# A change to a kernel

A Trainium2 kernel in Tile for eight cores. Each change is traced through the code before it is run; then its result is given, and at the end why.

## The inputs

From the reference program:

~~~python
D_MODEL = 1024
BATCH = 1
SEQ = 512
DEPTH = 1
HEAD_DIM = 64
MIX_WIDTH = D_MODEL
GROUP_WIDTH = MIX_WIDTH // 4
CONV_WIDTH = 3
POOL_WINDOWS = (2, 4, 8, 16)
POOL_GROUP = GROUP_WIDTH // len(POOL_WINDOWS)
DSA_HEADS = GROUP_WIDTH // HEAD_DIM
IDX_HEADS = 8
IDX_DIM = 64
DSA_TOPK_MAX = 256
MOBA_HEADS = GROUP_WIDTH // HEAD_DIM
MOBA_BLOCK = 256
MOBA_TOPB_MAX = 3
REL_BUCKETS = 32
REL_MAX_DIST = 128
N_ATTN_HEADS = DSA_HEADS + MOBA_HEADS
D_FF = -(-8 * D_MODEL // (3 * 256)) * 256
PLE_DIM = 256
Q_BLOCK = 128
MOBA_Q_BLOCK = 64
RMS_EPS = 1e-6
SPLIT_SIZES = (GROUP_WIDTH, GROUP_WIDTH, GROUP_WIDTH,
               GROUP_WIDTH,
               GROUP_WIDTH, GROUP_WIDTH, GROUP_WIDTH, IDX_HEADS * IDX_DIM, IDX_DIM, IDX_HEADS,
               GROUP_WIDTH, GROUP_WIDTH, GROUP_WIDTH)
IN_COLS = sum(SPLIT_SIZES)
kernel_name = "hybrid_conv_pool_dsa_moba_trunk"
_drawn_inputs = setup_float32
def setup_float32(seed: int = 0) -> dict:
    key = jax.random.key(0)
    ks = jax.random.split(key, 20)
    f32 = jnp.float32
    def nrm(k, shape, scale):
        return jax.random.normal(k, shape, f32) * scale
    def gain(k, shape):
        return 1.0 + 0.05 * jax.random.normal(k, shape, f32)
    return {
        "x": nrm(ks[0], (BATCH, SEQ, D_MODEL), 1.0),
        "p": nrm(ks[1], (DEPTH, BATCH, SEQ, PLE_DIM), 1.0),
        "rel_bias": nrm(ks[2], (N_ATTN_HEADS, REL_BUCKETS), 0.5),
        "g_mix_pre": gain(ks[3], (DEPTH, D_MODEL)),
        "w_in": nrm(ks[4], (DEPTH, D_MODEL, IN_COLS), D_MODEL ** -0.5),
        "conv_w": nrm(ks[5], (DEPTH, CONV_WIDTH, GROUP_WIDTH), CONV_WIDTH ** -0.5),
        "pool_w": nrm(ks[6], (DEPTH, len(POOL_WINDOWS), POOL_GROUP, POOL_GROUP), POOL_GROUP ** -0.5),
        "pool_scale": gain(ks[7], (DEPTH, GROUP_WIDTH)),
        "w_out": nrm(ks[8], (DEPTH, MIX_WIDTH, D_MODEL), MIX_WIDTH ** -0.5),
        "g_mix_post": gain(ks[9], (DEPTH, D_MODEL)),
        "g_ffn_pre": gain(ks[10], (DEPTH, D_MODEL)),
        "w_gate_up": nrm(ks[11], (DEPTH, D_MODEL, 2 * D_FF), D_MODEL ** -0.5),
        "w_down": nrm(ks[12], (DEPTH, D_FF, D_MODEL), D_FF ** -0.5),
        "g_ffn_post": gain(ks[13], (DEPTH, D_MODEL)),
        "g_ple": gain(ks[14], (DEPTH, D_MODEL)),
        "w_ple_gate": nrm(ks[15], (DEPTH, D_MODEL, D_MODEL), D_MODEL ** -0.5),
        "w_ple_proj": nrm(ks[16], (DEPTH, PLE_DIM, D_MODEL), PLE_DIM ** -0.5),
    }
def setup_float32(seed=0):
    import zlib
    import numpy as np
    out = dict(_drawn_inputs(seed))
    spreads = {}
    factors = {'g_ple': 23.858}
    for name, (base, spread) in spreads.items():
        noise = np.random.default_rng([zlib.crc32(name.encode()), seed]).standard_normal(out[name].shape)
        drawn = base * np.exp(spread * noise) if base else spread * noise
        out[name] = __import__('jax').numpy.asarray(drawn.astype(out[name].dtype))
    for name, factor in factors.items():
        out[name] = (out[name] * factor).astype(out[name].dtype)
    return out
def setup_inputs():
    return {k: jnp.asarray(v).astype(jnp.bfloat16) for k, v in setup_float32(0).items()}
~~~

## The kernel

This version passes the check below.

~~~python
import math
import ml_dtypes
import numpy as np
import concourse.bass as bass
from concourse import mybir
from concourse.replica_groups import get_cc_xor_peer_info
F32 = mybir.dt.float32
BF = mybir.dt.bfloat16
I32 = mybir.dt.int32
ALU = mybir.AluOpType
AF = mybir.ActivationFunctionType
AX = mybir.AxisListType.X
GRP = [list(range(8))]
NEG = -1.0e30
EPS = 1e-6
def input_shard_spec():
    return {}
def _bucket(n):
    n = np.maximum(n, 0)
    nf = np.maximum(n, 1).astype(np.float32)
    large = 16 + (np.log(nf / np.float32(16)) / np.float32(math.log(8.0)) * np.float32(16)).astype(np.int32)
    return np.where(n < 16, n, np.minimum(large, 31))
def _consts():
    bf = ml_dtypes.bfloat16
    c = {}
    i = np.arange(1024)
    d = 511 - i
    oh = np.zeros((33, 1024), np.float32)
    oh[_bucket(d), i] = 1.0
    oh[:, d < 0] = 0.0
    oh[32, d < 0] = NEG
    c["oh"] = oh.astype(bf)
    e64 = np.eye(64, dtype=np.float32)
    z = np.zeros((64, 64), np.float32)
    j64 = e64[::-1]
    j2 = np.block([[j64, z], [z, j64]])
    e0 = np.block([[e64, e64], [z, z]])
    e1 = np.block([[z, z], [e64, e64]])
    st = np.concatenate([e64, e64], 0)
    c["mats"] = np.concatenate([j2, e0, e1, st], 1).astype(bf)
    cm = np.zeros((8, 128, 256), np.float32)
    for h in range(2):
        s = 2 * np.arange(256) + h
        for k in range(8):
            t = 64 * k + np.arange(64)
            cm[k, 64 * h:64 * h + 64] = np.where(s[None] <= t[:, None], 1e-30, NEG)
    c["cm"] = cm.reshape(1024, 256).astype(bf)
    ic = np.zeros((8, 128, 2, 64), np.float32)
    for k in range(8):
        t = 64 * k + np.arange(64)
        for g, w in enumerate((2, 4, 8, 16)):
            ic[k, (g % 2) * 64:(g % 2) * 64 + 64, g // 2] = 1.0 / np.minimum(t + 1, w)
    c["ic"] = ic.reshape(1024, 128)
    return c
def kernel(tc, ins, outs):
    nc = tc.nc
    with (
        tc.sbuf_pool(name="sb", bufs=1) as P,
        tc.sbuf_pool(name="wk", bufs=2) as W,
        tc.psum_pool(name="ps", bufs=1) as PS,
        tc.tile_pool(name="dr", bufs=1, space=bass.MemoryType.DRAM) as DR,
        tc.manual_schedule(),
    ):
        _body(tc, nc, ins, outs[0], P, W, PS, DR)
def _body(tc, nc, ins, out, P, W, PS, DR):
    consts = {k: nc.inline_tensor(v, name="k_" + k) for k, v in _consts().items()}
    V, S, G, T = nc.vector, nc.scalar, nc.gpsimd, nc.tensor
    x, w_in = ins["x"][0], ins["w_in"][0]
    def bank(i, name, dt=F32):
        return PS.tile([128, 512 if dt == F32 else 1024], dt, name=name, tag=f"b{i}")
    def sb(name, shape, dt=BF, tag=None):
        return P.tile(shape, dt, name=name, tag=tag or name)
    def after(dma, inst):
        tc.add_manual_dep(dma.ins, inst.ins.name,
                          mybir.DependencyInfo(mybir.DependencyClass.Sync, mybir.DependencyReason.DATA),
                          reason="hold the load back")
    gpr = sb("gpr", [8, 128])
    S.dma_start(out=gpr[:], in_=ins["g_mix_pre"][0].rearrange("(k p) -> k p", p=128))
    relb = sb("relb", [8, 32])
    S.dma_start(out=relb[:], in_=ins["rel_bias"][:, :])
    oh = sb("oh", [33, 1024])
    S.dma_start(out=oh[:], in_=consts["oh"][:, :])
    S.preload_act_table_set("natural_log_exp_and_others")
    wkd = w_in.rearrange("(k p) f -> p k f", p=128)
    xa = sb("xa", [128, 4, 1024], tag="big0")
    for j in range(4):
        nc.sync.dma_start(out=xa[:, j, :], in_=x[128 * j:128 * j + 128, :])
    wik = sb("wik", [128, 8, 72])
    nc.sync.dma_start(out=wik[:], in_=wkd[:, :, 2304:2376])
    wiq = sb("wiq", [128, 8, 512], tag="big1")
    for q in range(4):
        nc.sync.dma_start(out=wiq[:, 2 * q:2 * q + 2], in_=wkd[:, 2 * q:2 * q + 2, 1792:2304])
    pid = nc.sync.partition_id()
    cm = sb("cm", [128, 256])
    nc.sync.dma_start(out=cm[:], in_=consts["cm"][bass.ds(pid * 128, 128), :])
    ones = sb("ones", [128, 128])
    G.memset(ones[:], 1.0)
    idt = sb("idt", [128, 128])
    G.affine_select(out=idt[:], in_=ones[:], pattern=[[-1, 128]], compare_op=ALU.is_equal, fill=0.0, base=0,
                    channel_multiplier=1)
    ident = idt[:]
    onesf = sb("onesf", [128, 128], F32)
    G.memset(onesf[:], 32.0)
    nhalf = sb("nhalf", [128, 1], F32)
    G.memset(nhalf[:], -0.5)
    qs = sb("qs", [128, 1], F32)
    G.memset(qs[:], 1.0)
    G.memset(qs[0:64], 0.125)
    zwin = sb("zwin", [128, 8, 80])
    G.memset(zwin[:, 0, 0:16], 0.0)
    eps = sb("eps", [128, 1], F32)
    G.memset(eps[:], EPS)
    ext = sb("ext", [128, 129], F32)
    G.memset(ext[:, 0:1], 3.0e38)
    bext = sb("bext", [128, 129], F32)
    G.memset(bext[:, 0:1], 3.0e38)
    relT = sb("relT", [33, 8])
    G.memset(relT[32:33, :], 1.0)
    blk = sb("blk", [128, 128])
    G.memset(blk[:], 0.0)
    for h in range(2):
        G.memset(blk[64 * h:64 * h + 64, 64 * h:64 * h + 64], 1.0)
    code = sb("code", [128, 256], I32)
    for h in range(2):
        G.iota(code[64 * h:64 * h + 64, :], pattern=[[-2, 256]], base=511 - h, channel_multiplier=0)
    gpid = G.partition_id()
    def warm(i, n):
        w = bank(i, "warm")
        for _ in range(n):
            T.matmul(w[:, 0:128], lhsT=ones[:], rhs=ones[:], start=True, stop=True)
    tpid = T.partition_id()
    own = bass.ds(tpid * 64, 64)
    warm(7, 18)
    pg = bank(4, "pg", BF)
    T.transpose(pg[:, 0:8], gpr[:], ident[0:8, 0:8])
    gp = sb("gp", [128, 8], F32)
    V.tensor_copy(out=gp[:], in_=pg[:, 0:8])
    prl = bank(6, "prl", BF)
    T.transpose(prl[0:32, 0:8], relb[:], ident[0:8, 0:8])
    S.copy(out=relT[0:32, :], in_=prl[0:32, 0:8])
    ss = sb("ss", [128, 4], F32)
    rs = sb("rs", [128, 4], F32)
    rsx = sb("rsx", [128, 4], F32)
    junk = sb("junk", [128, 1024])
    junk2 = sb("junk2", [128, 1024])
    xg = sb("xg", [128, 8, 512])
    pik = bank(5, "pik")
    PXB = ((0, 0, 0, 0, 1, 1, 2, 2), (3, 3, 3, 3, 4, 4, 7, 7))
    PXO = (0, 1, 2, 3, 0, 1, 0, 1)
    px = {}
    def sumsq(j, eng):
        if eng is V:
            V.scalar_tensor_tensor(out=junk2[:], in0=xa[:, j, :], scalar=1.0, in1=xa[:, j, :], op0=ALU.mult,
                                   op1=ALU.mult, accum_out=ss[:, j:j + 1])
        else:
            S.activation(out=junk[:], in_=xa[:, j, :], func=AF.Square, accum_out=ss[:, j:j + 1])
        G.tensor_scalar(out=ss[:, j:j + 1], in0=ss[:, j:j + 1], scalar1=1024 * EPS, scalar2=None, op0=ALU.add)
        G.tensor_tensor(out=rs[:, j:j + 1], in0=ss[:, j:j + 1], in1=nhalf[:], op=ALU.pow)
        G.tensor_scalar(out=rsx[:, j:j + 1], in0=rs[:, j:j + 1], scalar1=32.0, scalar2=None, op0=ALU.mult)
    def pxs(h, k):
        b = PXB[h][k]
        if b not in px:
            px[b] = bank(b, f"pxt{b}", BF)
        return px[b], 256 * PXO[k]
    def turn(j):
        for k in range(8):
            t, o = pxs(j // 2, k)
            o += 128 * (j % 2)
            T.transpose(t[:, o:o + 128], xa[:, j, 128 * k:128 * k + 128], ident)
    def evac(h):
        for k in range(8):
            t, o = pxs(h, k)
            src, o = t[:, o:o + 256], xg[:, k, 256 * h:256 * h + 256]
            if k < 6:
                V.tensor_scalar(out=o, in0=src, scalar1=gp[:, k:k + 1], scalar2=None, op0=ALU.mult)
            else:
                S.activation(out=o, in_=src, func=AF.Identity, scale=gp[:, k:k + 1])
    def ikmm(h):
        sl = slice(256 * h, 256 * h + 256)
        for k in range(8):
            T.matmul(pik[0:72, sl], lhsT=wik[:, k, 0:72], rhs=xg[:, k, sl], start=k == 0, stop=k == 7,
                     skip_group_check=True)
    def rbc(j):
        dg = sb(f"dg{j}", [128, 128], F32)
        V.tensor_scalar(out=dg[:], in0=ident, scalar1=rs[:, j:j + 1], scalar2=None, op0=ALU.mult)
        T.matmul(prs[:, 128 * j:128 * j + 128], lhsT=onesf[:], rhs=dg[:], start=True, stop=True)
    turn(0)
    sumsq(0, V)
    turn(1)
    sumsq(1, S)
    sumsq(2, S)
    pb = bank(6, "pb")
    for h in range(2):
        T.matmul(pb[64 * h:64 * h + 8, :], lhsT=relT[:], rhs=oh[:, 512 * h:512 * h + 512], start=True, stop=True)
    evac(0)
    turn(2)
    turn(3)
    ikmm(0)
    sumsq(3, S)
    evac(1)
    piq = [bank(2, "piqa"), bank(1, "piqb")]
    for k in range(8):
        T.matmul(pik[0:72, 256:512], lhsT=wik[:, k, 0:72], rhs=xg[:, k, 256:512], start=k == 0, stop=k == 7,
                 skip_group_check=True)
    bvs = sb("bvs", [8, 1024])
    for h in range(2):
        S.copy(out=bvs[:, 512 * h:512 * h + 512], in_=pb[64 * h:64 * h + 8, :])
    ikf = sb("ikf", [72, 512], F32)
    S.copy(out=ikf[:], in_=pik[0:72, :])
    iwT = sb("iwT", [8, 64])
    G.tensor_copy(out=iwT[:], in_=ikf[64:72, bass.ds(gpid * 64, 64)])
    prs = bank(0, "prs")
    for j in range(4):
        rbc(j)
    for k in range(8):
        for m in range(4):
            T.matmul(piq[m // 2][:, 64 * (m % 2):64 * (m % 2) + 64], lhsT=wiq[:, k, 128 * m:128 * m + 128],
                     rhs=xg[:, k, own], start=k == 0 and m % 2 == 0, stop=k == 7, skip_group_check=True)
    pwt = bank(3, "pwt", BF)
    T.transpose(pwt[0:64, 0:8], iwT[:], ident[0:8, 0:8])
    iw = sb("iw", [128, 8], F32)
    S.copy(out=iw[0:64], in_=pwt[0:64, 0:8])
    S.copy(out=iw[64:128], in_=pwt[0:64, 0:8])
    D = sb("D", [128, 4, 64])
    for h in range(2):
        sl = slice(64 * h, 64 * h + 64)
        G.tensor_tensor(out=D[sl], in0=idt[sl, sl].unsqueeze(1).to_broadcast([64, 4, 64]),
                        in1=iw[sl, h::2].unsqueeze(2).to_broadcast([64, 4, 64]), op=ALU.mult)
    warm(7, 4)
    ik = sb("ik", [64, 512])
    V.tensor_tensor(out=ik[:].rearrange("p (h i) -> p i h", h=2), in0=ikf[0:64].rearrange("p (i h) -> p i h", h=2),
                    in1=prs[0:64].rearrange("p (i h) -> p i h", h=2), op=ALU.mult)
    iq = [sb(f"iq{h}", [64, 4, 64]) for h in range(2)]
    for h in range(2):
        sl = slice(64 * h, 64 * h + 64)
        S.copy(out=iq[h][:, 0:2].rearrange("p m f -> p (m f)"), in_=piq[0][sl, 0:128])
        V.tensor_copy(out=iq[h][:, 2:4].rearrange("p m f -> p (m f)"), in_=piq[1][sl, 0:128])
    rB = sb("rB", [128, 512], F32)
    S.copy(out=rB[:], in_=prs[:])
    bvd = DR.tile([8, 1024], BF, name="bvd")
    hoff = pid * 64 + (pid >= 4) * 1096
    wqkv = sb("wqkv", [128, 8, 3, 64])
    for j in range(3):
        nc.sync.dma_start(out=wqkv[:, :, j, :], in_=wkd[:, :, bass.ds(hoff + 1024 + 256 * j, 64)])
    wz = sb("wz", [128, 8, 128])
    nc.sync.dma_start(out=wz[:], in_=wkd[:, :, bass.ds(pid * 128, 128)])
    mats = sb("mats", [128, 448])
    nc.sync.dma_start(out=mats[:], in_=consts["mats"][:, :])
    J2, E0, E1, st2 = mats[:, 0:128], mats[:, 128:256], mats[:, 256:384], mats[:, 384:448]
    xo = sb("xo", [64, 1024])
    nc.sync.dma_start(out=xo[:], in_=x[bass.ds(pid * 64, 64), :])
    ic = sb("ic", [128, 2, 64], F32)
    nc.sync.dma_start(out=ic[:].rearrange("p a b -> p (a b)"), in_=consts["ic"][bass.ds(pid * 128, 128), :])
    pown = sb("pown", [64, 256])
    nc.sync.dma_start(out=pown[:], in_=ins["p"][0, 0, bass.ds(pid * 64, 64), :])
    wo = sb("wo", [128, 8, 1024])
    wod = ins["w_out"][0].rearrange("(k p) f -> p k f", p=128)
    vecs = sb("vecs", [40, 128])
    for n, g in enumerate(("g_mix_post", "g_ffn_pre", "g_ffn_post", "g_ple")):
        nc.sync.dma_start(out=vecs[8 * n:8 * n + 8], in_=ins[g][0].rearrange("(k p) -> k p", p=128))
    nc.sync.dma_start(out=vecs[32:34], in_=ins["pool_scale"][0].rearrange("(k p) -> k p", p=128))
    nc.sync.dma_start(out=vecs[34:40], in_=ins["conv_w"][0].rearrange("w (k p) -> (w k) p", p=128))
    pw = sb("pw", [128, 2, 64])
    for h in range(2):
        nc.sync.dma_start(out=pw[64 * h:64 * h + 64], in_=ins["pool_w"][0].rearrange("(j g) c d -> g c j d", g=2)[h])
    nc.sync.dma_start(out=bvd[:], in_=bvs[:])
    wpp = sb("wpp", [128, 2, 1024])
    nc.sync.dma_start(out=wpp[:], in_=ins["w_ple_proj"][0].rearrange("(k p) f -> p k f", p=128))
    hb = sb("hb", [128, 4, 512])
    bap = bvd[:]
    for h in range(2):
        nc.sync.dma_start(out=hb[64 * h:64 * h + 64],
                          in_=bass.AP(bap.tensor, bap.offset + h * 1024 + 448 - pid * 64,
                                      [[1, 64], [2048, 4], [1, 512]]))
    psc = bank(3, "psc")
    T.matmul(psc[:, 0:256], lhsT=ident, rhs=cm[:], start=True, stop=False, skip_group_check=True)
    rls = []
    for m in range(4):
        rl = sb(f"rl{m}", [128, 512])
        for n, (i, a, b) in enumerate((((4, 0, 512),), ((7, 0, 512),), ((6, 0, 512),), ((1, 0, 256), (2, 256, 512)))[m]):
            pl = bank(i, "pl")
            for h in range(2):
                T.matmul(pl[64 * h:64 * h + 64, 0:b - a], lhsT=iq[h][:, m, :], rhs=ik[:, a:b], start=True, stop=True)
            if (m + n) % 2:
                V.tensor_scalar(out=rl[:, a:b], in0=pl[:, 0:b - a], scalar1=0.0, scalar2=None, op0=ALU.max)
            else:
                S.activation(out=rl[:, a:b], in_=pl[:, 0:b - a], func=AF.Relu)
        rls.append(rl)
    pqk = bank(5, "pqk")
    def qkmm(ks):
        for k in ks:
            T.matmul(pqk[:], lhsT=wqkv[:, k, 0:2, :], rhs=xg[:, k, :], start=k == 0, stop=k == 7)
    qkmm(range(0, 1))
    for m in range(4):
        for h in range(2):
            T.matmul(psc[64 * h:64 * h + 64, 0:256], lhsT=D[:, m, :], rhs=rls[m][:, 256 * h:256 * h + 256],
                     start=False, stop=m == 3, skip_group_check=True)
    sc = sb("sc", [128, 256], F32)
    V.scalar_tensor_tensor(out=sc[:].bitcast(I32), in0=psc[:, 0:256].bitcast(I32), scalar=-512, in1=code[:],
                           op0=ALU.bitwise_and, op1=ALU.bitwise_or)
    wrk = sb("wrk", [128, 256], F32)
    bq = sb("bq", [128, 1], F32)
    def topk(rounds, replace=True):
        for r in rounds:
            cur = sc if r == 0 else wrk
            V.max(out=ext[:, 1 + 8 * r:9 + 8 * r], in_=cur[:])
            if replace:
                V.match_replace(out=wrk[:], in_to_replace=ext[:, 1 + 8 * r:9 + 8 * r], in_values=cur[:],
                                imm_value=-3.0e38)
    kall = sb("kall", [64, 8, 512])
    qall = sb("qall", [64, 8, 64])
    vall = sb("vall", [128, 8, 4, 64])
    zr = sb("zr", [128, 8, 80])
    with tc.collective(replica_groups=GRP, shared_outs=[qall[:], kall[:], vall[:], zr[:]], sems=4) as cc:
        qkmm(range(1, 8))
        topk(range(0, 2))
        qk = sb("qk", [128, 512])
        V.scalar_tensor_tensor(out=qk[:], in0=pqk[:], scalar=qs[:], in1=rB[:], op0=ALU.mult, op1=ALU.mult)
        cc.remote_dma_broadcast_einops(kall[:], qk[64:128, :], remote_sem=cc.sems[0], repeat="R p f -> S p R f")
        cc.remote_dma_broadcast_einops(qall[:], qk[0:64, :].rearrange("p (s f) -> p s f", s=8),
                                       remote_sem=cc.sems[1], rearrange="R p S f -> S p R f")
        pv = bank(3, "pv")
        for j in range(4):
            for k in range(8):
                T.matmul(pv[:, 64 * j:64 * j + 64], lhsT=xg[:, k, 128 * j:128 * j + 128], rhs=wqkv[:, k, 2, :],
                         start=k == 0, stop=k == 7)
        vv = sb("vv", [128, 4, 64])
        for j in range(4):
            vev = S.activation(out=vv[:, j], in_=pv[:, 64 * j:64 * j + 64], func=AF.Identity, scale=rsx[:, j:j + 1])
        cc.remote_dma_broadcast_einops(vall[:], vv[:], remote_sem=cc.sems[2], repeat="R p j f -> S p R j f")
        def logits(a, p, last):
            T.matmul(a[:], lhsT=J2, rhs=hb[:, p, :], start=True, stop=False, skip_group_check=True)
            for h in range(2):
                T.matmul(a[64 * h:64 * h + 64, :], lhsT=qall[:, 2 * p + h, :], rhs=kall[:, 2 * p + h, :],
                         start=False, stop=last, skip_group_check=True)
            return a
        ppo = bank(3, "ppo", BF)
        for k in range(2):
            T.transpose(ppo[:, 64 * k:64 * k + 64], pown[:, 128 * k:128 * k + 128], ident[0:64, 0:64])
        poT = sb("poT", [128, 2, 64])
        S.copy(out=poT[:].rearrange("p k f -> p (k f)"), in_=ppo[:, 0:128])
        pvc = bank(0, "pvc", BF)
        T.transpose(pvc[:, 0:40], vecs[:], ident[0:40, 0:40])
        gv = sb("gv", [128, 40], F32)
        S.copy(out=gv[:], in_=pvc[:, 0:40])
        pxo2 = bank(7, "pxo2", BF)
        for k in range(8):
            T.transpose(pxo2[:, 64 * k:64 * k + 64], xo[:, 128 * k:128 * k + 128], ident[0:64, 0:64])
        xoT = sb("xoT", [128, 8, 64])
        S.copy(out=xoT[:], in_=pxo2[:, 0:512].rearrange("p (k f) -> p k f", k=8))
        cc.wait_inc(cc.sems[0], 16, acquire=[kall[:]])
        cc.wait_inc(cc.sems[1], 16, acquire=[qall[:]])
        a2 = logits(bank(4, "att"), 2, True)
        a3 = logits(bank(1, "att"), 3, True)
        pz = bank(2, "pz")
        for k in range(8):
            T.matmul(pz[:], lhsT=wz[:, k, :], rhs=xg[:, k, :], start=k == 0, stop=k == 7)
        zf = sb("zf", [128, 512], F32)
        S.copy(out=zf[:], in_=pz[:])
        G.tensor_tensor(out=zwin[:, :, 16:80], in0=zf[:].rearrange("p (s f) -> p s f", s=8),
                        in1=rB[:].rearrange("p (s f) -> p s f", s=8), op=ALU.mult)
        zev = G.tensor_copy(out=zwin[:, 1:8, 0:16], in_=zwin[:, 0:7, 64:80])
        cc.remote_dma_broadcast_einops(zr[:], zwin[:], remote_sem=cc.sems[3], rearrange="R p S f -> S p R f")
        ppw = bank(2, "ppw")
        for k in range(2):
            for h in range(2):
                T.matmul(ppw[64 * h:64 * h + 64, :], lhsT=poT[:, k, :], rhs=wpp[:, k, 512 * h:512 * h + 512],
                         start=k == 0, stop=k == 1, skip_group_check=True)
        pwh = sb("pwh", [128, 512])
        att = [logits(bank(5, "att"), 0, False), logits(bank(6, "att"), 1, False)]
        cc.wait_inc(cc.sems[2], 16, acquire=[vall[:]])
        cc.wait_inc(cc.sems[3], 16, acquire=[zr[:]])
    for q, g in ((3, vev), (1, zev), (0, None), (2, None)):
        d = nc.sync.dma_start(out=wo[:, 2 * q:2 * q + 2], in_=wod[:, 2 * q:2 * q + 2])
        if g is not None:
            after(d, g)
    wgu = sb("wgu", [128, 2, 8, 352])
    gud = ins["w_gate_up"][0].rearrange("(k p) f -> p k f", p=128)
    for q in range(2):
        for h in range(2):
            nc.sync.dma_start(out=wgu[:, h, 4 * q:4 * q + 4],
                              in_=gud[:, 4 * q:4 * q + 4, bass.ds(pid * 352 + 2816 * h, 352)])
    wdn = sb("wdn", [128, 3, 1024])
    wdd = ins["w_down"][0]
    nc.sync.dma_start(out=wdn[:, 0:2], in_=wdd[bass.ds(pid * 352, 256), :].rearrange("(k p) f -> p k f", p=128))
    nc.sync.dma_start(out=wdn[0:96, 2], in_=wdd[bass.ds(pid * 352 + 256, 96), :])
    def gB(n, a=0, b=8):
        return gv[:, 8 * n + a:8 * n + b].unsqueeze(2).to_broadcast([128, b - a, 64])
    yT = sb("yT", [128, 8, 64])
    st = {}
    def soft1(p, a):
        mx = W.tile([128, 1], F32, name="mx")
        V.tensor_reduce(out=mx[:], in_=a[:], axis=AX, op=ALU.max, negate=True)
        pr = W.tile([128, 512], BF, name="pr")
        sm = W.tile([128, 1], F32, name="sm")
        S.activation(out=pr[:], in_=a[:], func=AF.Exp, bias=mx[:], accum_out=sm[:])
        st[p] = pr, sm
    def av1(p, i):
        pt = bank(i, "pt", BF)
        for t in range(4):
            T.transpose(pt[:, 128 * t:128 * t + 128], st[p][0][:, 128 * t:128 * t + 128], ident)
        st[p] += (pt,)
    def cp(p, eng=None):
        ptb = W.tile([128, 4, 2, 64], BF, name="ptb")
        o = ptb[:].rearrange("p a b c -> p (a b c)")
        pt = st[p][3]
        if eng is V:
            V.tensor_copy(out=o, in_=pt[:, 0:512])
        else:
            S.copy(out=o, in_=pt[:, 0:512])
        st[p] += (ptb,)
    def inv_v(p):
        rc = W.tile([128, 1], F32, name="rc")
        V.reciprocal(out=rc[:], in_=st[p][1][:])
        sr = W.tile([128, 64], BF, name="sr")
        V.tensor_scalar(out=sr[:], in0=st2, scalar1=rc[:], scalar2=None, op0=ALU.mult)
        st[p] += (sr,)
    def inv_p(p, i):
        pc = bank(i, "pc")
        T.matmul(pc[:, 0:64], lhsT=blk[:], rhs=st[p][2][:], start=True, stop=True)
        rcb = W.tile([128, 64], F32, name="rcb")
        S.copy(out=rcb[:], in_=pc[:, 0:64])
        st[p] += (rcb,)
    def av2(p, i):
        ptb, rcb = st[p][4:]
        po = bank(i, "po")
        for t in range(4):
            for h in range(2):
                T.matmul(po[64 * h:64 * h + 64, 0:64], lhsT=vall[:, 2 * p + h, t, :], rhs=ptb[:, t, h, :],
                         start=t == 0, stop=t == 3, skip_group_check=True)
        V.tensor_tensor(out=yT[:, 4 + p, :], in0=po[:, 0:64], in1=rcb[:], op=ALU.mult)
    zh = sb("zh", [128, 2, 80], F32)
    G.tensor_tensor(out=zh[:], in0=zr[:, 2:4, :], in1=zr[:, 0:2, :], op=ALU.mult)
    s2 = sb("s2", [128, 2, 80], F32)
    G.tensor_tensor(out=s2[:, :, 1:80], in0=zr[:, 6:8, 1:80], in1=zr[:, 6:8, 0:79], op=ALU.add)
    s4 = sb("s4", [128, 2, 80], F32)
    G.tensor_tensor(out=s4[:, :, 3:80], in0=s2[:, :, 3:80], in1=s2[:, :, 1:78], op=ALU.add)
    s8 = sb("s8", [128, 80], F32)
    G.tensor_tensor(out=s8[:, 7:80], in0=s4[:, 1, 7:80], in1=s4[:, 1, 3:76], op=ALU.add)
    s16 = sb("s16", [128, 80], F32)
    G.tensor_tensor(out=s16[:, 15:80], in0=s8[:, 15:80], in1=s8[:, 7:72], op=ALU.add)
    pd = sb("pd", [128, 2, 64], F32)
    for g, s in enumerate((s2[:, 0, :], s4[:, 0, :], s8[:], s16[:])):
        sl = slice(64 * (g % 2), 64 * (g % 2) + 64)
        G.tensor_tensor(out=pd[sl, g // 2, :], in0=s[sl, 16:80], in1=ic[sl, g // 2, :], op=ALU.mult)
    pdb = sb("pdb", [128, 2, 64])
    G.tensor_tensor(out=pdb[:], in0=pd[:], in1=zr[:, 6:8, 16:80], op=ALU.subtract)
    def taps():
        for w in range(3):
            t = sb(f"ct{w}", [128, 2, 64], F32)
            for k in range(2):
                S.activation(out=t[:, k], in_=zh[:, k, 14 + w:78 + w], func=AF.Identity,
                             scale=gv[:, 34 + 2 * w + k:35 + 2 * w + k])
            ct.append(t)
        G.tensor_tensor(out=ct[0][:], in0=ct[0][:], in1=ct[1][:], op=ALU.add)
        G.tensor_tensor(out=ct[0][:], in0=ct[0][:], in1=ct[2][:], op=ALU.add)
        G.tensor_tensor(out=yT[:, 0:2, :], in0=ct[0][:], in1=zr[:, 4:6, 16:80], op=ALU.mult)
    ct = []
    topk(range(2, 6))
    soft1(2, a2)
    topk([6])
    soft1(3, a3)
    topk([7, 8, 9])
    xog = sb("xog", [128, 8, 64])
    G.tensor_tensor(out=xog[:], in0=xoT[:], in1=gB(1), op=ALU.mult)
    gg = sb("gg", [128, 16], F32)
    G.tensor_tensor(out=gg[:, 0:8], in0=gv[:, 0:8], in1=gv[:, 8:16], op=ALU.mult)
    G.tensor_tensor(out=gg[:, 8:16], in0=gv[:, 16:24], in1=gv[:, 24:32], op=ALU.mult)
    V.tensor_copy(out=bq[0:64], in_=ext[64:128, 41:42])
    V.tensor_copy(out=bq[64:128], in_=ext[0:64, 41:42])
    topk([10], False)
    flag = sb("flag", [128, 1])
    V.tensor_tensor(out=flag[:], in0=ext[:, 88:89], in1=bq[:], op=ALU.is_gt)
    ls, rc, dg, pt = {}, {}, {}, {}
    for p in (2, 3):
        ls[p] = W.tile([128, 1], F32, name="ls")
        S.activation(out=ls[p][:], in_=st[p][1][:], func=AF.Ln)
    for p in (2, 3):
        rc[p] = W.tile([128, 1], F32, name="rcm")
        S.activation(out=rc[p][:], in_=ls[p][:], func=AF.Exp, scale=-1.0)
    for p in (2, 3):
        dg[p] = W.tile([128, 128], BF, name="dgm")
        S.activation(out=dg[p][:], in_=ident, func=AF.Identity, scale=rc[p][:])
    S.mul(out=pwh[:], in_=ppw[:], mul=0.5)
    for p in (2, 3):
        pt[p] = bank(4 if p == 2 else 1, "pt")
        for t in range(4):
            T.matmul(pt[p][:, 128 * t:128 * t + 128], lhsT=st[p][0][:, 128 * t:128 * t + 128], rhs=dg[p][:], start=True,
                     stop=True)
        ptb = W.tile([128, 4, 2, 64], BF, name="ptb")
        S.copy(out=ptb[:].rearrange("p a b c -> p (a b c)"), in_=pt[p][:])
        st[p] += (ptb,)
    for p in (2, 3):
        po = bank(4 if p == 2 else 1, "po")
        for t in range(4):
            for h in range(2):
                T.matmul(po[64 * h:64 * h + 64, 0:64], lhsT=vall[:, 2 * p + h, t, :], rhs=st[p][2][:, t, h, :],
                         start=t == 0, stop=t == 3, skip_group_check=True)
        S.copy(out=yT[:, 4 + p, :], in_=po[:, 0:64])
    pmx = bank(7, "pmx")
    def wout(kt, start, stop):
        for m in range(8):
            T.matmul(pmx[:, 64 * m:64 * m + 64], lhsT=wo[:, kt, 128 * m:128 * m + 128], rhs=yT[:, kt, :],
                     start=start and m == 0, stop=stop, skip_group_check=True)
    wout(6, True, False)
    wout(7, False, False)
    warm(3, 8)
    cnt = sb("cnt", [1, 1], I32)
    pfl = bank(3, "pfl")
    T.matmul(pfl[0:1, 0:1], lhsT=flag[:], rhs=ones[:, 0:1], start=True, stop=True)
    S.copy(out=cnt[:], in_=pfl[0:1, 0:1])
    taps()
    thr = sb("thr", [128, 1], F32)
    mneg = sb("mneg", [128, 256])
    def merge(lo):
        n = 129 - 2 * lo
        V.tensor_copy(out=bext[0:64, max(lo, 1):lo + n], in_=ext[64:128, max(lo, 1):lo + n])
        V.tensor_copy(out=bext[64:128, max(lo, 1):lo + n], in_=ext[0:64, max(lo, 1):lo + n])
        mn = W.tile([128, 129], F32, name="mn")
        bx = bext[:]
        V.tensor_tensor(out=mn[:, 0:n], in0=ext[:, lo:lo + n],
                        in1=bass.AP(bx.tensor, bx.offset + 128 - lo, [list(bx.ap[0]), [-1, n]]), op=ALU.min)
        V.tensor_reduce(out=thr[:], in_=mn[:, 0:n], axis=AX, op=ALU.max)
        V.tensor_scalar(out=mneg[:], in0=sc[:], scalar1=thr[:], scalar2=NEG, op0=ALU.is_lt, op1=ALU.mult)
        for p in (0, 1):
            T.matmul(att[p][:, 0::2], lhsT=E0, rhs=mneg[:], start=False, stop=True, skip_group_check=True)
            T.matmul(att[p][:, 1::2], lhsT=E1, rhs=mneg[:], start=False, stop=True, skip_group_check=True)
    merge(40)
    more = nc.values_load(cnt[:], engines=[mybir.EngineType.DVE, mybir.EngineType.PE], min_val=0, max_val=128,
                          skip_runtime_bounds_check_because="a count of flags on 128 partitions")
    with tc.If(more > 0):
        for r in range(10, 15):
            V.match_replace(out=wrk[:], in_to_replace=ext[:, 1 + 8 * r:9 + 8 * r], in_values=wrk[:], imm_value=-3.0e38)
            V.max(out=ext[:, 9 + 8 * r:17 + 8 * r], in_=wrk[:])
        for p in (0, 1):
            logits(att[p], p, False)
        merge(0)
    soft1(0, att[0])
    soft1(1, att[1])
    def ggB(n):
        return gg[:, 8 * n:8 * n + 8].unsqueeze(2).to_broadcast([128, 8, 64])
    inv_v(0)
    av1(0, 0)
    cp(0, V)
    inv_p(0, 2)
    inv_v(1)
    av1(1, 1)
    cp(1)
    av2(0, 0)
    inv_p(1, 4)
    pp = bank(3, "pp")
    for j in range(2):
        for h in range(2):
            sl = slice(64 * h, 64 * h + 64)
            T.matmul(pp[sl, 64 * j:64 * j + 64], lhsT=pw[sl, j, :], rhs=pdb[sl, j, :], start=True, stop=True)
    av2(1, 1)
    for j in range(2):
        V.tensor_scalar(out=yT[:, 2 + j, :], in0=pp[:, 64 * j:64 * j + 64], scalar1=gv[:, 32 + j:33 + j], scalar2=None,
                        op0=ALU.mult)
    for kt in (2, 3):
        wout(kt, False, False)
    for kt in (0, 1):
        wout(kt, False, False)
    wout(4, False, False)
    wout(5, False, True)
    def rstd_mm(sq, i):
        pn = bank(i, "pn")
        for m in range(8):
            T.matmul(pn[:, 0:64], lhsT=ones[:], rhs=sq[:, m, :], start=m == 0, stop=m == 7)
        return pn
    def rstd_fin(pn, name):
        ln = W.tile([128, 64], F32, name="ln")
        S.activation(out=ln[:], in_=pn[:, 0:64], func=AF.Ln, scale=1.0 / 1024, bias=eps[:])
        rb = sb(name, [128, 64])
        S.activation(out=rb[:], in_=ln[:], func=AF.Exp, scale=-0.5)
        return rb[:].unsqueeze(1).to_broadcast([128, 8, 64])
    wC = sb("wC", [128, 8, 128])
    G.tensor_copy(out=wC[:, :, 0:96], in_=wgu[:, 0, :, 256:352])
    G.tensor_copy(out=wC[:, :, 96:128], in_=wgu[:, 1, :, 320:352])
    CH = ((0, 2), (2, 8))
    x1g = [sb(f"x1g{i}", [128, b - a, 64]) for i, (a, b) in enumerate(CH)]
    hall = [sb(f"hall{i}", [128, 8, b - a, 64]) for i, (a, b) in enumerate(CH)]
    hr = sb("hr", [128, 8, 64])
    with tc.collective(replica_groups=GRP, shared_outs=[h[:] for h in hall] + [hr[:]], sems=3) as cc:
        mix = pmx[:].rearrange("p (m f) -> p m f", m=8)
        sq = sb("sq1", [128, 8, 64])
        for h in range(2):
            S.activation(out=sq[:, 4 * h:4 * h + 4], in_=mix[:, 4 * h:4 * h + 4], func=AF.Square)
        rb = rstd_fin(rstd_mm(sq, 2), "r1")
        u = sb("u1", [128, 8, 64])
        V.tensor_tensor(out=u[:], in0=mix, in1=ggB(0), op=ALU.mult)
        warm(3, 30)
        for i, (a, b) in enumerate(CH):
            V.tensor_tensor(out=u[:, a:b], in0=u[:, a:b], in1=rb[:, a:b], op=ALU.mult)
            V.tensor_tensor(out=x1g[i][:], in0=u[:, a:b], in1=xog[:, a:b], op=ALU.add)
            cc.remote_dma_broadcast_einops(hall[i][:], x1g[i][:], remote_sem=cc.sems[i], repeat="R p k f -> S p R k f")
        t1 = sb("t1a", [128, 8, 64])
        V.tensor_tensor(out=t1[:], in0=mix, in1=gB(0), op=ALU.mult)
        V.tensor_tensor(out=t1[:], in0=t1[:], in1=rb, op=ALU.mult)
        x1 = sb("x1", [128, 8, 64])
        V.tensor_tensor(out=x1[:], in0=t1[:], in1=xoT[:], op=ALU.add)
        sq = sb("sq2", [128, 8, 64])
        S.activation(out=sq[:], in_=x1[:], func=AF.Square)
        cc.wait_inc(cc.sems[0], 16, acquire=[hall[0][:]])
        hid = sb("hid", [128, 3, 512])
        NM = (128, 128, 96)
        pC, pD = bank(0, "pC"), bank(1, "pD")
        pgu = [(bank(2 * m + 2, f"pgt{m}"), bank(2 * m + 3, f"put{m}")) for m in range(2)]
        def rest(i):
            a, b = CH[i]
            for k in range(a, b):
                T.matmul(pC[:], lhsT=wC[:, k, :], rhs=hall[i][:, :, k - a, :], start=k == 0, stop=k == 7,
                         skip_group_check=True)
            for k in range(a, b):
                for h in range(2):
                    T.matmul(pD[64 * h:64 * h + 64, 0:256], lhsT=wgu[:, 1, k, 256:320],
                             rhs=hall[i][:, 4 * h:4 * h + 4, k - a, :], start=k == 0, stop=k == 7,
                             skip_group_check=True)
        def gateup(m, i):
            a, b = CH[i]
            for h in range(2):
                for k in range(a, b):
                    T.matmul(pgu[m][h][:], lhsT=wgu[:, h, k, 128 * m:128 * m + 128],
                             rhs=hall[i][:, :, k - a, :], start=k == 0, stop=k == 7, skip_group_check=True)
        rest(0)
        gateup(0, 0)
        rb2 = rstd_fin(rstd_mm(sq, 6), "r2")
        S.preload_act_table(AF.Tanh)
        gateup(1, 0)
        cc.remote_dma_broadcast_einops(hr[:], rb2[:, 0], remote_sem=cc.sems[2], repeat="R p f -> S p R f")
        cc.wait_inc(cc.sems[1], 16, acquire=[hall[1][:]])
        cc.wait_inc(cc.sems[2], 16, acquire=[hr[:]])
    rest(1)
    for m in range(2):
        gateup(m, 1)
    hold = None
    hrf = hr[:].rearrange("p r f -> p (r f)")
    for m, n, pg_ in ((2, 96, pC), (0, 128, pgu[0][0]), (1, 128, pgu[1][0])):
        ga = W.tile([128, 512], F32, name="ga")
        V.tensor_tensor(out=ga[0:n], in0=pg_[0:n, :], in1=hrf[0:n], op=ALU.mult)
        th = W.tile([128, 512], BF, name="th")
        t = S.activation(out=th[0:n], in_=ga[0:n], func=AF.Tanh, scale=0.5)
        hold = hold or t
        gr = W.tile([128, 512], BF, name="gr")
        V.tensor_tensor(out=gr[0:n], in0=ga[0:n], in1=hrf[0:n], op=ALU.mult)
        ta = W.tile([128, 512], BF, name="ta")
        V.scalar_tensor_tensor(out=ta[0:n], in0=th[0:n], scalar=1.0, in1=gr[0:n], op0=ALU.add, op1=ALU.mult)
        for r, t, up in (((slice(0, 64), slice(0, 256), pD[0:64, 0:256]), (slice(0, 64), slice(256, 512), pD[64:128, 0:256]),
                          (slice(64, 96), slice(0, 512), pC[96:128, :])) if m == 2 else
                         ((slice(0, 128), slice(0, 512), pgu[m][1][:]),)):
            V.scalar_tensor_tensor(out=hid[r, m, t], in0=ta[r, t], scalar=0.5, in1=up, op0=ALU.mult, op1=ALU.mult)
    x1c = sb("x1c", [128, 8, 64])
    G.tensor_tensor(out=x1c[:], in0=x1[:], in1=gB(3), op=ALU.mult)
    pgd = ins["w_ple_gate"][0].rearrange("(k p) f -> p k f", p=128)
    wpg = [sb(f"wpg{q}", [128, 4, 1024], tag=f"big{q}") for q in range(2)]
    for q in range(4):
        d = nc.sync.dma_start(out=wpg[q // 2][:, 2 * (q % 2):2 * (q % 2) + 2], in_=pgd[:, 2 * q:2 * q + 2])
        if q == 0:
            after(d, hold)
    S.preload_act_table_set("natural_log_exp_and_others")
    MC = ((0, 3), (3, 5), (5, 7), (7, 8))
    fp = [sb(f"fp{c}", [128, 8, b - a, 64]) for c, (a, b) in enumerate(MC)]
    fr = [sb(f"fr{c}", [128, 8, b - a, 64]) for c, (a, b) in enumerate(MC)]
    pfs = [bank(6, "pfsa"), bank(5, "pfsb")]
    with tc.collective(replica_groups=GRP, shared_outs=[f[:] for f in fr], sems=4) as cc:
        pf = {}
        def down(m, kts):
            if m not in pf:
                pf[m] = bank((7, 0, 1, 2, 3, 7, 0, 1)[m], "pf")
            for kt in kts:
                n = NM[kt]
                T.matmul(pf[m][:], lhsT=wdn[0:n, kt, 128 * m:128 * m + 128], rhs=hid[0:n, kt, :], start=kt == 2,
                         stop=kt == 1)
        def fev(m):
            c = [i for i, (a, b) in enumerate(MC) if a <= m < b][0]
            o = fp[c][:, :, m - MC[c][0], :]
            src = pf[m][:].rearrange("p (s f) -> p s f", s=8)
            if m % 2:
                S.copy(out=o, in_=src)
            else:
                V.tensor_copy(out=o, in_=src)
            if m + 1 == MC[c][1]:
                cc.remote_dma_broadcast_einops(fr[c][:], fp[c][:], remote_sem=cc.sems[c],
                                               rearrange="R p S m f -> S p R m f")
        for m in range(5):
            down(m, (2, 0))
        for m in range(5):
            down(m, (1,))
            fev(m)
        for m in range(5, 8):
            down(m, (2, 0, 1))
            fev(m)
        for c, (a, b) in enumerate(MC):
            cc.wait_inc(cc.sems[c], 16, acquire=[fr[c][:]])
    for c, (a, b) in enumerate(MC):
        for r in range(8):
            o = 64 * (a % 5)
            T.matmul(pfs[c // 2][:, o:o + 64 * (b - a)], lhsT=ident, rhs=fr[c][:, r], start=r == 0,
                     stop=r == 7)
    sq = sb("sq4", [128, 8, 64])
    u, t1 = sb("u2", [128, 8, 64]), sb("t1b", [128, 8, 64])
    for p, (a, b) in enumerate(((0, 5), (5, 8))):
        f = pfs[p][:, 0:64 * (b - a)].rearrange("p (m f) -> p m f", f=64)
        S.activation(out=sq[:, a:b], in_=f, func=AF.Square)
        V.tensor_tensor(out=u[:, a:b], in0=f, in1=gg[:, 8 + a:8 + b].unsqueeze(2).to_broadcast([128, b - a, 64]),
                        op=ALU.mult)
        V.tensor_tensor(out=t1[:, a:b], in0=f, in1=gB(2, a, b), op=ALU.mult)
    rb = rstd_fin(rstd_mm(sq, 4), "r3")
    S.preload_act_table(AF.Tanh)
    warm(7, 26)
    V.tensor_tensor(out=t1[:], in0=t1[:], in1=rb, op=ALU.mult)
    V.tensor_tensor(out=u[:], in0=u[:], in1=rb, op=ALU.mult)
    x2 = sb("x2", [128, 8, 64])
    V.tensor_tensor(out=x2[:], in0=t1[:], in1=x1[:], op=ALU.add)
    h3 = sb("h3", [128, 8, 64])
    V.tensor_tensor(out=h3[:], in0=u[:], in1=x1c[:], op=ALU.add)
    sq3 = sb("sq3", [128, 8, 64])
    S.activation(out=sq3[:], in_=x2[:], func=AF.Square)
    pn3 = bank(3, "pn3")
    px2 = bank(4, "px2")
    ms3 = sb("ms3", [128, 1], F32)
    r3 = sb("r3", [128, 1], F32)
    def rows():
        for k in range(8):
            for h in range(2):
                T.matmul(pn3[64 * h:64 * h + 64, 0:1], lhsT=sq3[:, k, :], rhs=ones[:, 0:1], start=k == 0, stop=k == 7,
                         skip_group_check=True)
        V.tensor_scalar(out=ms3[:], in0=pn3[:, 0:1], scalar1=4.0 / 1024, scalar2=4 * EPS, op0=ALU.mult, op1=ALU.add)
        G.tensor_tensor(out=r3[:], in0=ms3[:], in1=nhalf[:], op=ALU.pow)
        for m in range(8):
            h = m // 4
            T.matmul(px2[64 * h:64 * h + 64, 128 * (m % 4):128 * (m % 4) + 128], lhsT=x2[:, m, :], rhs=ident,
                     start=True, stop=True)
    fin = [sb(f"fin{c}", [128, 256]) for c in range(2)]
    fall = [sb(f"fall{c}", [128, 8, 256]) for c in range(2)]
    for c in range(2):
        G.memset(fall[c][:], 0.0)
    od = out[0].rearrange("(r p) (h c f) -> c h p r f", p=64, h=2, c=2)
    with tc.collective(replica_groups=GRP, shared_outs=[f[:] for f in fall], sems=2) as cc:
        for c in range(2):
            sl = slice(256 * c, 256 * c + 256)
            pgl = bank(c, "pgl")
            for k in range(8):
                for h in range(2):
                    T.matmul(pgl[64 * h:64 * h + 64, 0:256], lhsT=h3[:, k, :],
                             rhs=wpg[k // 4][:, k % 4, 512 * h + 256 * c:512 * h + 256 * c + 256],
                             start=k == 0, stop=k == 7, skip_group_check=True)
                if c == 0 and k == 4:
                    rows()
            tg = W.tile([128, 256], BF, name="tg")
            S.activation(out=tg[:], in_=pgl[:, 0:256], func=AF.Tanh, scale=r3[:])
            gpw = W.tile([128, 256], F32, name="gpw")
            V.scalar_tensor_tensor(out=gpw[:], in0=tg[:], scalar=1.0, in1=pwh[:, sl], op0=ALU.add, op1=ALU.mult)
            V.tensor_tensor(out=fin[c][:], in0=gpw[:], in1=px2[:, sl], op=ALU.add)
        nc.sync.dma_start(out=od[0, 0][:, 0], in_=fin[0][0:64])
        nc.sync.dma_start(out=od[0, 1][:, 0], in_=fin[0][64:128])
        for arm in tc.SwitchCoreId([mybir.EngineType.Pool], n=128):
            me = arm.logical % 8
            if me == 0:
                cc.wait_entry_barrier(synchronizes=[f[:] for f in fall])
            for c in range(2):
                if me:
                    to = get_cc_xor_peer_info(arm.logical, me)
                    cc.remote_dma(fall[c][:, me], fin[c][:], remote_sem=cc.sems[c], pid=to.peer_pid,
                                  routing_id=to.peer_routing_id, dma_engine_mask=to.peer_dma_mask)
                else:
                    n = sum(get_cc_xor_peer_info(arm.logical + r, r).peer_dma_mask.bit_count() for r in range(1, 8))
                    cc.wait_inc(cc.sems[c], n, acquire=[fall[c][:]])
    nc.sync.dma_start(out=od[0, 0][:, 1:8], in_=fall[0][0:64, 1:8])
    nc.scalar.dma_start(out=od[0, 1][:, 1:8], in_=fall[0][64:128, 1:8])
    nc.sync.dma_start(out=od[1, 0][:, 1:8], in_=fall[1][0:64, 1:8])
    nc.scalar.dma_start(out=od[1, 1][:, 1:8], in_=fall[1][64:128, 1:8])
    nc.sync.dma_start(out=od[1, 0][:, 0], in_=fin[1][0:64])
    nc.scalar.dma_start(out=od[1, 1][:, 0], in_=fin[1][64:128])
~~~

## The check

Each version is built for the chip and then run in the instruction-level simulator with its race detector on. The run must end, and the outputs must be finite and agree with the reference within bounds. A version can fail by a data race, a semaphore race, a deadlock, NaN or inf, wrong values, a read of memory that it has not written, or a refusal by the build. The simulator fills memory that was never written with NaN and refuses most reads of bytes that still belong to an earlier tile. Tile gives a tile its slot at its first write; tiles of one tag take their slots in the order in which the code first writes them, while other ready work may be reordered; a deadlock over slots is found when the kernel is built.

## Change 1, to the kernel above

~~~diff
--- before.py
+++ after.py
@@ -244,15 +244,23 @@
         nc.sync.dma_start(out=wqkv[:, :, j, :], in_=wkd[:, :, bass.ds(hoff + 1024 + 256 * j, 64)])
     wz = sb("wz", [128, 8, 128])
     nc.sync.dma_start(out=wz[:], in_=wkd[:, :, bass.ds(pid * 128, 128)])
+    nc.sync.dma_start(out=bvd[:], in_=bvs[:])
     mats = sb("mats", [128, 448])
     nc.sync.dma_start(out=mats[:], in_=consts["mats"][:, :])
     J2, E0, E1, st2 = mats[:, 0:128], mats[:, 128:256], mats[:, 256:384], mats[:, 384:448]
     xo = sb("xo", [64, 1024])
     nc.sync.dma_start(out=xo[:], in_=x[bass.ds(pid * 64, 64), :])
+    hb = sb("hb", [128, 4, 512])
+    bap = bvd[:]
+    for h in range(2):
+        nc.sync.dma_start(out=hb[64 * h:64 * h + 64],
+                          in_=bass.AP(bap.tensor, bap.offset + h * 1024 + 448 - pid * 64,
+                                      [[1, 64], [2048, 4], [1, 512]]))
     ic = sb("ic", [128, 2, 64], F32)
     nc.sync.dma_start(out=ic[:].rearrange("p a b -> p (a b)"), in_=consts["ic"][bass.ds(pid * 128, 128), :])
     pown = sb("pown", [64, 256])
     nc.sync.dma_start(out=pown[:], in_=ins["p"][0, 0, bass.ds(pid * 64, 64), :])
+    wpp = sb("wpp", [128, 2, 1024])
     wo = sb("wo", [128, 8, 1024])
     wod = ins["w_out"][0].rearrange("(k p) f -> p k f", p=128)
     vecs = sb("vecs", [40, 128])
@@ -263,15 +271,6 @@
     pw = sb("pw", [128, 2, 64])
     for h in range(2):
         nc.sync.dma_start(out=pw[64 * h:64 * h + 64], in_=ins["pool_w"][0].rearrange("(j g) c d -> g c j d", g=2)[h])
-    nc.sync.dma_start(out=bvd[:], in_=bvs[:])
-    wpp = sb("wpp", [128, 2, 1024])
-    nc.sync.dma_start(out=wpp[:], in_=ins["w_ple_proj"][0].rearrange("(k p) f -> p k f", p=128))
-    hb = sb("hb", [128, 4, 512])
-    bap = bvd[:]
-    for h in range(2):
-        nc.sync.dma_start(out=hb[64 * h:64 * h + 64],
-                          in_=bass.AP(bap.tensor, bap.offset + h * 1024 + 448 - pid * 64,
-                                      [[1, 64], [2048, 4], [1, 512]]))
     psc = bank(3, "psc")
     T.matmul(psc[:, 0:256], lhsT=ident, rhs=cm[:], start=True, stop=False, skip_group_check=True)
     rls = []
@@ -327,6 +326,7 @@
         vv = sb("vv", [128, 4, 64])
         for j in range(4):
             vev = S.activation(out=vv[:, j], in_=pv[:, 64 * j:64 * j + 64], func=AF.Identity, scale=rsx[:, j:j + 1])
+        after(nc.sync.dma_start(out=wpp[:], in_=ins["w_ple_proj"][0].rearrange("(k p) f -> p k f", p=128)), vev)
         cc.remote_dma_broadcast_einops(vall[:], vv[:], remote_sem=cc.sems[2], repeat="R p j f -> S p R j f")
         def logits(a, p, last):
             T.matmul(a[:], lhsT=J2, rhs=hb[:, p, :], start=True, stop=False, skip_group_check=True)
@@ -348,10 +348,6 @@
             T.transpose(pxo2[:, 64 * k:64 * k + 64], xo[:, 128 * k:128 * k + 128], ident[0:64, 0:64])
         xoT = sb("xoT", [128, 8, 64])
         S.copy(out=xoT[:], in_=pxo2[:, 0:512].rearrange("p (k f) -> p k f", k=8))
-        cc.wait_inc(cc.sems[0], 16, acquire=[kall[:]])
-        cc.wait_inc(cc.sems[1], 16, acquire=[qall[:]])
-        a2 = logits(bank(4, "att"), 2, True)
-        a3 = logits(bank(1, "att"), 3, True)
         pz = bank(2, "pz")
         for k in range(8):
             T.matmul(pz[:], lhsT=wz[:, k, :], rhs=xg[:, k, :], start=k == 0, stop=k == 7)
@@ -361,6 +357,10 @@
                         in1=rB[:].rearrange("p (s f) -> p s f", s=8), op=ALU.mult)
         zev = G.tensor_copy(out=zwin[:, 1:8, 0:16], in_=zwin[:, 0:7, 64:80])
         cc.remote_dma_broadcast_einops(zr[:], zwin[:], remote_sem=cc.sems[3], rearrange="R p S f -> S p R f")
+        cc.wait_inc(cc.sems[0], 16, acquire=[kall[:]])
+        cc.wait_inc(cc.sems[1], 16, acquire=[qall[:]])
+        a2 = logits(bank(4, "att"), 2, True)
+        a3 = logits(bank(1, "att"), 3, True)
         ppw = bank(2, "ppw")
         for k in range(2):
             for h in range(2):
@@ -370,7 +370,7 @@
         att = [logits(bank(5, "att"), 0, False), logits(bank(6, "att"), 1, False)]
         cc.wait_inc(cc.sems[2], 16, acquire=[vall[:]])
         cc.wait_inc(cc.sems[3], 16, acquire=[zr[:]])
-    for q, g in ((3, vev), (1, zev), (0, None), (2, None)):
+    for q, g in ((3, None), (1, zev), (0, None), (2, None)):
         d = nc.sync.dma_start(out=wo[:, 2 * q:2 * q + 2], in_=wod[:, 2 * q:2 * q + 2])
         if g is not None:
             after(d, g)
~~~

### Trace

1. Hunks in order.
 - Hunk 1: the store `bvd[:] <- bvs[:]` moves up behind `wz`; the two `hb` loads move up behind `xo`; `wpp = sb(...)` stays early, without its load. All are on the sync queue, with tags `hb`, `wpp` and `bvd`.
 - Hunk 2: the old store, `wpp` load and `hb` loads go.
 - Hunk 3: the `wpp` load reappears inside the first collective, held by `after(..., vev)`.
 - Hunks 4 and 5: the waits on `cc.sems[0]` and `cc.sems[1]`, with `a2` (bank 4) and `a3` (bank 1), move behind the `pz` matmuls (bank 2), `zf`, `zwin`, `zev` and the `zr` send.
 - Hunk 6: `wo` quarter q=3 loses its hold on `vev`.

2. Does the early store read `bvs` before it is written? `bvs = sb("bvs", [8, 1024])` is filled by `S.copy(out=bvs[:, 512*h:...], in_=pb[64*h:64*h+8, :])`, h=0 covering columns 0–511 and h=1 512–1023. Both copies stand above the `bvd` tile, so the store still follows them in the text and Tile records a read after write. `pb` needs `relT` and `oh`, fed by the scalar queue's DMAs and a Pool memset, so nothing the store waits for sits behind it on sync.

3. Can `hb` read `bvd` too soon? The Trainium skill, on DMA, says two DMAs on one queue are not ordered and that the reader must wait on the first one's completion semaphore. Here the store to tile `bvd` precedes, in the text, the loads through `bap.tensor`, which is `bvd`'s tensor, so Tile has the dependency to turn into that wait. Indices: for pid=7, h=0 the start is 448-448=0; for pid=0, h=1 it is 1472, and the last element is 1472+63+6144+511=8190, inside 8192. The AP is unchanged and in bounds.

4. Does a sync-queue stall close a cycle? After `wz`, sync waits for `bvs`, then for the store to land, then issues `ic`, `pown`, `vecs`, `pw`. Their consumers (`ppo`, `pvc`, `pdb`) come later on PE and Pool. `bvs` needs none of them. No cycle.

5. `wpp` load. Its hold is `vev`, at the loop's last trip j=3, already bound when `after` runs. `vev` needs `pv`, hence `xg` and `wqkv`, and `wqkv` is issued earlier on sync; `rsx` comes from Pool. So `vev` can complete while sync sits at this load. The first reader is `T.matmul(ppw..., rhs=wpp[:, k, ...])`, later in the text, and the load writes all of [128, 2, 1024]. The tile is named before, and its slot comes at that first write; tag `wpp` has no other tile. The total over tags is unchanged.

6. Is a plain DMA inside a collective odd? The last collective already has `nc.sync.dma_start(out=od[0, 0][:, 0], in_=fin[0][0:64])` in its body, so the form is in use with local operands only.

7. The moved waits. The order is now sends for `kall` (sems[0]), `qall` (1), `vall` (2) and `zr` (3), then waits 0 and 1, then 2 and 3, each for 16. Each semaphore has one broadcast and one wait, so no different increment can meet a wait. `logits` for p=2 reads `qall[:, 4]`, `qall[:, 5]` and the same `kall` rows; p=3 reads 6 and 7. Both calls still follow `acquire=[kall[:]]` and `acquire=[qall[:]]`.

8. Could the earlier `zr` send wait on something behind the waits? `zwin` needs `zf` and `rB`; `zf` needs `pz`; `pz` needs `wz` and `xg`. None needs `kall` or `qall`. Every core therefore sends all four before waiting, which loosens the cross-core dependence. `zwin[:, 0, 0:16]` is memset and 16:80 is written in full; `zev` fills slices 1–7 of 0:16, so the sent tile is fully written.

9. PSUM. Bank 2 order: `pl` piece, `pz`, `ppw`, as before; `ppw` waits for the `zf` copy. Bank 4: `pl`, then `a2`. Bank 1: `pl` piece, then `a3`. No tag's order changes. `a2` opens with `start=True` and adds with `start=False` in its own bank, so `pz` cannot clear its bits.

10. `wo` q=3 without a hold: the tile `wo` is fresh, with no earlier accessor, so the dependency was for timing only. q=1 still waits for `zev`, which now precedes the waits; q=0 and q=2 follow on sync. `wout(6, ...)` reads q=3 through the tracked tile write.

11. Weighing: no fault was found. The riskiest new access is the early `hb` read of `bvd`, closed by the store `nc.sync.dma_start(out=bvd[:], in_=bvs[:])` standing ahead of it on a tracked tile. The forecast is a pass, with slight doubt over a held DMA inside the first collective.

Verdict before the run: it passes the check (chance of passing: 91 in 100).

### Result

The version passed the check.

## Why change 1 passed

A near version read memory that it had not written, or went out of bounds:

~~~text
concourse.bass_interp.WorkerFailure: Worker process crashed during simulation: 2 (exit code 1), 3 (exit code 1), 4 (exit code 1), 5 (exit code 1), 6 (exit code 1), 8 (exit code 1)
Worker 2 raised RuntimeError: Attempt to read data for sbuf tensor wpp_380 (id: 52) accessed memory that's uninitialized
(The other workers' errors are in this exception's `raised`, and on stderr.)
~~~

From that version to this one:

~~~diff
--- before.py
+++ after.py
@@ -327,4 +327,5 @@
         for j in range(4):
             vev = S.activation(out=vv[:, j], in_=pv[:, 64 * j:64 * j + 64], func=AF.Identity, scale=rsx[:, j:j + 1])
+        after(nc.sync.dma_start(out=wpp[:], in_=ins["w_ple_proj"][0].rearrange("(k p) f -> p k f", p=128)), vev)
         cc.remote_dma_broadcast_einops(vall[:], vv[:], remote_sem=cc.sems[2], repeat="R p j f -> S p R j f")
         def logits(a, p, last):
@@ -370,5 +371,4 @@
         cc.wait_inc(cc.sems[2], 16, acquire=[vall[:]])
         cc.wait_inc(cc.sems[3], 16, acquire=[zr[:]])
-    after(nc.sync.dma_start(out=wpp[:], in_=ins["w_ple_proj"][0].rearrange("(k p) f -> p k f", p=128)), vev)
     for q, g in ((3, None), (1, zev), (0, None), (2, None)):
         d = nc.sync.dma_start(out=wo[:, 2 * q:2 * q + 2], in_=wod[:, 2 * q:2 * q + 2])
~~~

The place where this could most easily have broken is the moved `wpp` load. Hunk 2 removes it from the early sync-queue run, and hunk 3 puts it back inside the first collective, held behind `vev`. Its reader is `T.matmul(ppw[64 * h:64 * h + 64, :], lhsT=poT[:, k, :], rhs=wpp[:, k, 512 * h:512 * h + 512], ...)`. The load, `after(nc.sync.dma_start(out=wpp[:], ...), vev)`, stands before that matmul in the text and fills all of [128, 2, 1024], so the dependency tracking makes the matmul wait for it.

In the near version the same load stood after the collective, hence after the `ppw` matmuls. Those had no earlier writer to wait for, and the run stopped with "sbuf tensor wpp_380 (id: 52) accessed memory that's uninitialized". The message names the tensor, not the reader; the `ppw` matmuls are the only printed readers. The manual dependency on `vev` is in both versions and only delays the load; it does not order a reader.

The early `hb` loads are safe by the same rule, since `nc.sync.dma_start(out=bvd[:], in_=bvs[:])` stands ahead of them. The rule that a write must precede its read in the text comes from the code and the message together.

On a chip. No chip run of this version is shown, and a pass in the simulator leaves that open.

The trace in hindsight. The forecast was right. Step 5 decided it: the load is issued earlier in the text than `ppw` and covers the whole tile; the near run confirms that this position matters.

Step 4, "Their consumers (`ppo`, `pvc`, `pdb`)": false for `pdb`, which reads `pd` and `zr`. `ic` is read by `pd` and `pw` by `pp`; both come later, so the conclusion stands.

Step 8, "Every core therefore sends all four before waiting": false. `cc.wait_inc` by default executes nothing; the `a2` matmuls on PE wait for `kall` and `qall`, possibly while Pool still prepares `zwin`. No cycle follows, since `zr` needs neither.

The result settles the closing doubt about a held DMA inside the first collective, for the simulator.

To carry over. When a tile's load is moved later or held behind another instruction, check that its `dma_start` still stands before the tile's first reader in the text; a manual dependency that delays the load does not make a reader written earlier wait for it.
